# A change to a kernel

A Trainium2 kernel in Tile. Each change is traced through the code before it is run; then its result is given, and at the end why.

## The inputs

From the reference program:

~~~python
D_MODEL = 1024
BATCH = 1
SEQ = 256
DEPTH = 2
N_A_LAYERS = DEPTH // 2
N_B_LAYERS = DEPTH - N_A_LAYERS
D_FF = 2816
MOBA_HEADS = 16
MOBA_HEAD_DIM = D_MODEL // MOBA_HEADS
MOBA_BLOCK = 256
MOBA_TOPK = 3
MOBA_Q_CHUNK = 64
REL_BUCKETS = 32
REL_MAX_DIST = 128
MLA_HEADS = 16
MLA_Q_LORA = 384
MLA_KV_LORA = 256
MLA_NOPE = 64
MLA_ROPE = 32
MLA_V = 64
MLA_QK = MLA_NOPE + MLA_ROPE
ATTN_Q_BLOCK = 128
ROPE_BASE = 10000.0
EPS = 1e-6
NEG = -1e30
kernel_name = "yoco_moba_mla_macaron_adaln"
_drawn_inputs = setup_inputs
def setup_inputs(seed: int = 0) -> dict:
    key = jax.random.key(seed)
    ks = iter(jax.random.split(key, 32))
    D, F = D_MODEL, D_FF
    NA, NB = N_A_LAYERS, N_B_LAYERS
    def nrm(shape, fan_in, mult=1.0):
        return jax.random.normal(next(ks), shape, jnp.float32) * (mult * fan_in ** -0.5)
    def gain(shape):
        return 1.0 + 0.02 * jax.random.normal(next(ks), shape, jnp.float32)
    def small(shape, s=0.02):
        return s * jax.random.normal(next(ks), shape, jnp.float32)
    x = jax.random.normal(next(ks), (BATCH, SEQ, D), jnp.float32)
    c = jax.random.normal(next(ks), (BATCH, D), jnp.float32)
    offsets = jax.random.randint(next(ks), (BATCH,), 0, 1024, dtype=jnp.int32)
    positions = offsets[:, None] + jnp.arange(SEQ, dtype=jnp.int32)[None, :]
    return {
        "x": x,
        "c": c,
        "positions": positions,
        "ada_w": nrm((DEPTH, D, 9 * D), D, 0.5),
        "ada_b": small((DEPTH, 9 * D)),
        "norm_g": gain((DEPTH, 3, D)),
        "ffn_w_gate": nrm((DEPTH, 2, D, F), D),
        "ffn_w_up": nrm((DEPTH, 2, D, F), D),
        "ffn_w_down": nrm((DEPTH, 2, F, D), F),
        "rel_bias": small((REL_BUCKETS, MOBA_HEADS), 0.5),
        "moba_w_qkv": nrm((NA, D, 3 * MOBA_HEADS * MOBA_HEAD_DIM), D),
        "moba_q_g": gain((NA, MOBA_HEAD_DIM)),
        "moba_k_g": gain((NA, MOBA_HEAD_DIM)),
        "moba_w_o": nrm((NA, MOBA_HEADS * MOBA_HEAD_DIM, D), MOBA_HEADS * MOBA_HEAD_DIM),
        "kv_ada_w": nrm((D, 2 * D), D, 0.5),
        "kv_ada_b": small((2 * D,)),
        "kv_norm_g": gain((D,)),
        "w_dkv": nrm((D, MLA_KV_LORA + MLA_ROPE), D),
        "kv_a_norm_g": gain((MLA_KV_LORA,)),
        "w_uk": nrm((MLA_KV_LORA, MLA_HEADS * MLA_NOPE), MLA_KV_LORA),
        "w_uv": nrm((MLA_KV_LORA, MLA_HEADS * MLA_V), MLA_KV_LORA),
        "mla_k_g": gain((MLA_QK,)),
        "mla_w_dq": nrm((NB, D, MLA_Q_LORA), D),
        "mla_q_a_norm_g": gain((NB, MLA_Q_LORA)),
        "mla_w_uq": nrm((NB, MLA_Q_LORA, MLA_HEADS * MLA_QK), MLA_Q_LORA),
        "mla_q_g": gain((NB, MLA_QK)),
        "mla_w_o": nrm((NB, MLA_HEADS * MLA_V, D), MLA_HEADS * MLA_V),
    }
def setup_inputs(seed=0):
    import zlib
    import numpy as np
    out = dict(_drawn_inputs(seed))
    spreads = {}
    factors = {'ada_b': 2.707,
     'norm_g': 8.0,
     'moba_q_g': 8.0,
     'moba_k_g': 8.0,
     'kv_ada_b': 8.0,
     'kv_norm_g': 8.0,
     'kv_a_norm_g': 22.368,
     'mla_k_g': 23.12,
     'mla_q_a_norm_g': 8.0,
     'mla_q_g': 8.0}
    for name, (base, spread) in spreads.items():
        noise = np.random.default_rng([zlib.crc32(name.encode()), seed]).standard_normal(out[name].shape)
        drawn = base * np.exp(spread * noise) if base else spread * noise
        out[name] = __import__('jax').numpy.asarray(drawn.astype(out[name].dtype))
    for name, factor in factors.items():
        out[name] = (out[name] * factor).astype(out[name].dtype)
    return out
~~~

## The kernel

This version passes the check below. Parts that the changes do not touch are left out, as marked.

~~~python
import bisect
import heapq
import math
from contextlib import ExitStack, contextmanager
import concourse.bass as bass
import concourse.tile as tile
from concourse import mybir
from concourse.masks import make_identity
from concourse._compat import with_exitstack
F32 = mybir.dt.float32
F32R = mybir.dt.float32r
BF16 = mybir.dt.bfloat16
I32 = mybir.dt.int32
AF = mybir.ActivationFunctionType
ALU = mybir.AluOpType
AX = mybir.AxisListType
PSUM = bass.MemoryType.PSUM
DRAM = bass.MemoryType.DRAM
P = 128
D = 1024
KD = D // P
S = 256
NT = S // P
F = 2816
KF = F // P
FB = 512
MERGED = ((0, 0), (0, 1), (1, 0), (1, 1))
B1 = 6
FIRST_A = 1024
H = 16
DH = 64
GH = 4
NG = H // GH
QL = 384
KVL = 256
RO = 32
HR = RO // 2
QK = 96
EPS = 1e-6
NEG = -1e30
NB = 32
BUCKET_EDGES = [19, 21, 24, 27, 31, 35, 40, 46, 52, 59, 67, 77, 87, 99, 113]
ROPE_INV = [1.0, 0.5623413324356079, 0.3162277638912201, 0.17782793939113617,
# ... lines 44 to 50 left out
MAGIC = 12582912.0
LOOK = 1
LAG = 11
SIDE_TO = 6
ROPE_AT = 9
HOOKS = (3, 7)
CHAIN = 4.5
T_WAIT = 5.6
TQ_WAIT = 5.4
TK_WAIT = 4.6
S_WAIT = 2.4
PT_WAIT = 5.0
AV_WAIT = 2.6
LAT_WAIT = 5.0
G_WAIT = 2.6
BIAS_WAIT = 3.0
MOBA_PACE = 98.0
FFN_PACE = 172.0
NORMS = [(0, 0), (0, 1), (0, 2), (1, 0), (1, 1), (1, 2), "kv"]
NK = KD * len(NORMS)
def vectors():
    for layer in range(2):
        for sub in range(3):
            if (layer, sub) == (1, 1):
                yield "kv", 0
                yield "kv", 1
            for i in range(3):
                yield (layer, sub), i
# ... lines 79 to 114 left out
def lay_out(v):
    import numpy as np
    def tiled(w, kt):
        return w.reshape(kt, P, -1).transpose(1, 0, 2).reshape(-1)
    out = {"w": np.concatenate([
        tiled(np.concatenate([v[n][at][k0 * P:(k0 + kt) * P, c:c + cols] for n, at, c in parts], axis=1), kt)
        for parts, k0, kt, cols in weight_tiles()])}
# ... lines 122 to 124 left out
    mats, cols, rows = [], np.zeros((P, 3, NK), np.float32), []
# ... lines 126 to 135 left out
    gains = np.concatenate([v["norm_g"].reshape(6 * KD, P), v["kv_norm_g"].reshape(KD, P)])
# ... lines 137 to 139 left out
    more = [v["c"].reshape(KD, P).T, pos.view(np.float32).reshape(NT, P).T]
    for n in ("moba_q_g", "moba_k_g"):
        more.append(np.tile(v[n][0], 2)[:, None])
    for g in (v["mla_q_g"][0], v["mla_k_g"]):
        more += [np.concatenate([g[:DH], np.ones(P - DH, np.float32)])[:, None], np.tile(g[None, DH:], (P, 1))]
# ... lines 145 to 148 left out
    out["tab"] = np.concatenate([*[np.tile(x, (4, 1)) for x in (table[1:], table[:-1], end)], *keys], axis=1)
# ... lines 150 to 152 left out
def bcast_row(ap, n, parts=P):
    return bass.AP(tensor=ap.tensor, offset=ap.offset, ap=[[0, parts], [1, n]])
WAKE = 100.0
SWITCH = 95.0
COLD = 5600.0
TABLE = 1280.0
RATE = 330.0
FIRST_RATE = 405.0
FLIGHT = 8
HELD = 40e3
SOON = 600.0
MARGIN = 400.0
GATE_MARGIN = 3000.0
ROUND_OF_ORDER = 4
ENGINES = ("PE", "DVE", "Activation", "Pool", "SP")
def elements(ap):
    return math.prod(c for _, c in ap.ap[1:])
def duration(i, aps):
    kind, e = type(i).__name__, i.engine.name
    n = max([elements(x) for x in aps] or [0])
    if kind == "InstDMACopy":
        return (700.0 if e == "Pool" else 330.0), 0.0
    if e == "PE":
        if kind != "InstMatmult":
            return 12.0, 12.0
        cols, dt = elements(aps[-1]), i.ins[0].dtype
        if i.is_transpose:
            c = 109.0
        elif dt == F32R:
            c = max(256, cols) / 2.4 + 13.3
        elif dt == F32:
            c = 114.0 if aps[-1].ap[0][1] == DH else 2 * max(112.0, cols / 1.2 + 2.5)
        else:
            c = max(29.0, cols / 2.4 + 7.0)
        return c, c + 165.0
    psum = any(x.tensor.space == PSUM for x in aps)
    if e == "DVE":
        if kind == "InstTensorScalarPtr":
            full = len([x for x in aps if elements(x) == n]) > 2
            d = 205.0 + (1.05 if full else 0.54) * n if n > 8 else 155.0
            if aps[-1].tensor.dtype == mybir.dt.bfloat16 and n > 8:
                d = 267.0 + 0.42 * n
        elif kind == "InstTensorCopy":
# ... lines 196 to 198 left out
        else:
            d = 155.0 + 1.09 * n if kind in ("InstISA", "InstCustomDveAnt") else 150.0 + 1.045 * n
        return max(d - 83.0, 40.0), d
    if e == "Activation":
        d = (165.0 if psum else 195.0) + 0.845 * n + 95.0 * (len(aps) - 2) + 15.0 * (len(i.outs) > 1)
        return d - 110.0, d
    if e == "Pool":
# ... lines 206 to 211 left out
class Order:
    def __init__(self, nc, tc, rank, held, late, anchor):
        self.tc, self.rank, self.held = tc, rank, held
        self.tiles = {t.name: t for t in tc.info.tiles}
        self.ins, self.pre, self.aps = [], [], []
        self.uses, self.opened = {}, {}
        closed, seen, masks = [], {}, {}
        for i in nc.cur_bb.bb.instructions:
            kind = type(i).__name__
            if kind == "BassTilePoolBoundary":
                if i.op == "release":
                    closed.append(i.bass_pool_name)
                else:
                    self.opened[i.bass_pool_name] = list(closed)
            elif kind != "InstRegisterMove":
                self.add(i, seen, masks)
        n = len(self.ins)
        self.eng = [i.engine.name for i in self.ins]
        self.dma = [type(i).__name__ == "InstDMACopy" for i in self.ins]
        self.cost = [duration(i, a) for i, a in zip(self.ins, self.aps)]
        self.table = [{"Silu": "s", "Sin": "s", "Exp": "e"}.get(str(getattr(i, "func", "")).rsplit(".", 1)[-1])
                      if e == "Activation" else None for i, e in zip(self.ins, self.eng)]
        self.succ, self.after = [[] for _ in range(n)], [[] for _ in range(n)]
        self.npre = [len(p) for p in self.pre]
        for j, p in enumerate(self.pre):
            for i in p:
                self.succ[i].append(j)
        index = {i.name: k for k, i in enumerate(self.ins)}
# ... lines 240 to 264 left out
    def add(self, i, seen, masks):
        me, pre, aps = len(self.ins), set(), []
        for out, xs in ((False, i.ins), (True, i.outs)):
            for ap in [x.bass_ap for x in xs if getattr(x, "bass_ap", None) is not None]:
                aps.append(ap)
                t = self.tiles.get(ap.tensor.name)
                if t is None:
                    continue
                if t.space == DRAM:
                    p0, m = ap.offset, 1
                    p1 = p0 + sum(abs(s) * (c - 1) for s, c in ap.ap) + 1
                elif t.space == PSUM:
                    p0, p1, m = 0, P, 1
                else:
                    size = math.prod(ap.tensor.shape[1:])
                    p0 = ap.offset // size
                    p1 = p0 + ap.ap[0][1]
                    key = ap.offset % size, tuple(tuple(d) for d in ap.ap[1:])
                    if key not in masks:
                        m = 1 << key[0]
                        for step, count in reversed(key[1]):
                            one = m
                            for j in range(1, count if step else 1):
                                m |= one << (step * j)
                        masks[key] = m
                    m = masks[key]
                mine = seen.setdefault(t.name, [])
                for j, w, q0, q1, m2 in mine:
                    if (w or out or t.space == PSUM) and j != me and q0 < p1 and p0 < q1 and m & m2:
                        pre.add(j)
                if out:
                    mine[:] = [u for u in mine if not (p0 <= u[2] and u[3] <= p1 and u[4] | m == m)]
                mine.append((me, out, p0, p1, m))
                us = self.uses.setdefault(t.name, [])
                if us[-1:] != [me]:
                    us.append(me)
        self.ins.append(i)
        self.pre.append(pre)
        self.aps.append(aps)
    def transfer(self, k):
        a, o = self.aps[k][0], self.aps[k][-1]
        run = 4 * min(x.ap[-1][1] if x.ap[-1][0] == 1 else 1 for x in (a, o))
        eff = 1.0 if run >= 1024 else 0.93 if run >= 512 else 0.5 if run >= 128 else 0.03
        return 4 * elements(o) * o.ap[0][1] / (RATE * eff)
    def needs(self, pe_time):
        need = [1e12] * len(self.ins)
        for k in range(len(self.ins) - 1, -1, -1):
            then = [need[s] for s in self.succ[k]]
            then += [need[self.uses[self.next_tile[t]][0]] for t in self.tiles_of[k] if t in self.next_tile]
            d = min(then) - WAKE if then else 1e12
            d -= 2200.0 + self.transfer(k) if self.dma[k] else self.cost[k][1]
            if self.eng[k] == "PE" and not (type(self.ins[k]).__name__ == "InstMatmult" and self.ins[k].is_transpose):
                d = min(d, pe_time[k])
            need[k] = min([d] + [need[s] - 1.0 for s in self.after[k]])
# ... lines 319 to 327 left out
        at = dict.fromkeys(self.rings, 0)
# ... lines 329 to 347 left out
        def consider(k):
            r = ready[k]
            for t in self.tiles_of[k]:
                if t not in granted:
                    waiting.setdefault(t, []).append(k)
                    if t not in asked:
                        asked[t] = True
                        grant(self.ring[t])
                    return
                r = max(r, granted[t] + (WAKE if granted[t] else 0.0))
            r = ready[k] = max(r, self.held.get(self.ins[k].name, 0.0))
            heapq.heappush(known[self.eng[k]], (r, k))
# ... lines 360 to 466 left out
    def apply(self):
        info = mybir.DependencyInfo(mybir.DependencyClass.NoSync, mybir.DependencyReason.DATA)
        for ks in self.work_out()[1].values():
            for a, b in zip(ks, ks[1:]):
                self.tc.add_manual_dep(self.ins[b], self.ins[a].name, info, reason="order")
@with_exitstack
def trunk(ctx: ExitStack, tc: tile.TileContext, a: dict, out: bass.AP):
    nc = tc.nc
    cp = ctx.enter_context(tc.tile_pool(name="cp", bufs=1))
    rawp = ctx.enter_context(tc.tile_pool(name="rawp", bufs=3))
    splitp = ctx.enter_context(tc.tile_pool(name="splitp", bufs=8))
    adap = ctx.enter_context(tc.tile_pool(name="adap", bufs=3))
    modp = ctx.enter_context(tc.tile_pool(name="modp", bufs=2))
    hp = ctx.enter_context(tc.tile_pool(name="hp", bufs=1))
    tp = ctx.enter_context(tc.tile_pool(name="tp", bufs=2))
    sp = ctx.enter_context(tc.tile_pool(name="sp", bufs=8))
    dp = ctx.enter_context(tc.tile_pool(name="dp", bufs=1, space=DRAM))
    ps_mm = ctx.enter_context(tc.tile_pool(name="ps_mm", bufs=4, space=PSUM))
    ps_tr = ctx.enter_context(tc.tile_pool(name="ps_tr", bufs=3, space=PSUM))
    ps_ada = ctx.enter_context(tc.tile_pool(name="ps_ada", bufs=1, space=PSUM))
    uid = [0]
    def nm(s):
        uid[0] += 1
        return f"{s}_{uid[0]}"
# ... lines 491 to 494 left out
    def later(us, fn):
        uid[0] += 1
        bisect.insort(pend, (clock[0] + us, uid[0], fn))
    def run_next():
        assert pend
        was, busy[0] = busy[0], True
        pend.pop(0)[2]()
        busy[0] = was
    def until(cond):
        while not cond():
            run_next()
    def pe(us):
        clock[0] += us
        if busy[0]:
            return
        while pend and pend[0][0] <= clock[0]:
            run_next()
        while pace[0] and clock[0] >= pace[1]:
            pace[1] += pace[0]
            ada(1)
    def drain():
        while pend:
            run_next()
    first_rank, held, late, last_ffn = {}, {}, set(), []
    @contextmanager
    def noted(names):
        n = len(nc.cur_bb.bb.instructions)
        yield
        names.update(i.name for i in nc.cur_bb.bb.instructions[n:])
    @contextmanager
    def ranked(j):
        names = set()
        with noted(names):
            yield
        first_rank.update((n, j) for n in names)
    ident = cp.tile([P, P], F32, name="ident")
    make_identity(nc, ident)
    ones_r = cp.tile([P, P], F32R, name="ones_r")
    ones = ones_r.bitcast(F32)
    nc.vector.memset(ones, 1.0)
    ident_b = cp.tile([P, P], BF16, name="ident_b")
    nc.vector.tensor_copy(ident_b, ident)
    mhalf = cp.tile([P, 8], F32, name="mhalf")
    nc.vector.memset(mhalf, -0.5)
    xs = [cp.tile([P, D], F32, name=f"x{t}") for t in range(NT)]
    pos_f = a["positions"].rearrange("o s -> (o s)")
    all_cols = cp.tile([P, 3 * NK + KD + NT + 4 + 2 * RO], F32, name="cols")
# ... lines 542 to 546 left out
    cols, cact = all_cols[:, :3 * NK].rearrange("p (i c) -> p i c", i=3), places["c"]
    m_cols = cp.tile([P, 2, NK], F32, name="m_cols")
    c_b = cp.tile([P, D], F32, name="c_b")
    def split(src, n):
        hi = splitp.tile([P, n], F32R, tag="hi", name=nm("hi"))
        lo = splitp.tile([P, n], F32R, tag="lo", name=nm("lo"))
        nc.scalar.activation(hi, src, AF.Copy)
        nc.vector.tensor_tensor(lo, src, hi.bitcast(F32), op=ALU.subtract)
        return hi, lo
    def col_slice(i, key, k0=0, n=KD):
        c0 = NORMS.index(key) * KD + k0
        return (m_cols if i < 2 else cols)[:, i, c0:c0 + n]
    def column(key, i, k, wt):
        c = NORMS.index(key) * KD + k
        nc.vector.tensor_tensor_reduce(wt, wt, c_b, 1.0, cols[:, i, c:c + 1], op0=ALU.mult, op1=ALU.add,
                                       accum_out=m_cols[:, i, c:c + 1])
    def scale_col(key, k0=0, n=KD):
        s = col_slice(1, key, k0, n)
        nc.vector.scalar_tensor_tensor(s, s, 1.0, col_slice(2, key, k0, n), op0=ALU.add, op1=ALU.mult)
    mods = {}
    ready = set()
    def mod(*key):
        until(lambda: key in ready)
        return mods.get(key)
    def ada_tile(j, k):
        wt = adap.tile([P, D], F32, tag="adaw", name=nm("adaw"))
        nc.sync.dma_start(wt, a["ada"][j, k])
        return wt
    def ada_cols(j, key, i):
        for k in range(KD):
            column(key, i, k, ada_tile(j, k))
            if k < KD - 1:
                yield
        if i:
            scale_col(key)
        ready.add((key, ("sh", "sc")[i]))
        yield
    def ada_gate(j, key, row):
        for k in range(KD):
            with noted(late if key == (1, 2) else set()):
                if k == 0:
                    acc = adap.tile([P, D], F32, tag="acc", name=nm("acc"), bufs=1)
# ... lines 589 to 594 left out
        t = mods[key, "g"] = modp.tile([P, D], F32, tag="gate", name=nm("gate"))
        def sums():
            for hh in range(2):
                pt = ps_ada.tile([P, 512], F32, tag="ada", name=nm("adaps"))
                sl = slice(hh * 512, (hh + 1) * 512)
                nc.tensor.matmul(pt, ones_r, ahi[:, sl], start=True, stop=False)
                nc.tensor.matmul(pt, ones_r, alo[:, sl], start=False, stop=True)
                pe(0.44)
                nc.scalar.activation(t[:, sl], pt, AF.Copy, scale=1.0 if key[1] == 1 else 0.5)
            ready.add((key, "g"))
        later(3.0, sums)
        yield
    def ada_stream():
        row = 0
        for j, (key, i) in enumerate(vectors()):
            if i == 2:
                yield from ada_gate(j, key, row)
                row += 1
            elif key != (0, 0):
                yield from ada_cols(j, key, i)
    ada_it = ada_stream()
    ada_done = [0]
    def ada(n):
        for _ in range(n):
            if next(ada_it, "end") != "end":
                ada_done[0] += 1
    def ada_pace(vectors, us, wait=0.0):
        n = vectors * KD - ada_done[0]
        pace[0] = (us - wait) / n if n > 0 else None
        pace[1] = clock[0] + wait + (pace[0] or 0.0)
    def ada_until(vectors):
        pace[0] = None
        while ada_done[0] < vectors * KD:
            ada(1)
    wsrc = weight_tiles()
    wq, wpos = [], [0]
    def wload():
        parts, k0, kt, cols = next(wsrc)
        cols *= len(parts)
        raw = rawp.tile([P, kt * cols], F32, tag="raw", name=nm("raw"))
# ... lines 635 to 637 left out
        per = max(1, 1024 // cols)
# ... lines 639 to 646 left out
    def ahead(n):
        while len(wq) < n and n_tiles[0]:
            n_tiles[0] -= 1
            wq.append(wload())
    def nextw(look=LOOK):
        ahead(look + 1)
        return wq.pop(0)
    def mm3(ps, lh, ll, rh, rl, start, stop):
        nc.tensor.matmul(ps, lh, rh, start=start, stop=False)
        nc.tensor.matmul(ps, lh, rl, start=False, stop=False)
        nc.tensor.matmul(ps, ll, rh, start=False, stop=stop)
        pe(3 * max(256, rh.shape[-1]) * 0.422e-3)
    def mm_tile():
        return ps_mm.tile([P, 512], F32, tag="mm", name=nm("mm"))
    def tr_tile():
        return ps_tr.tile([P, 512], F32, tag="tr", name=nm("tr"))
    def at_tile():
        return ps_tr.tile([P, 512], F32, tag="tr", name=nm("at"))
    def split_evac(hi, lo, ps):
        nc.scalar.activation(hi, ps, AF.Copy)
        return nc.vector.tensor_tensor(lo, ps, hi.bitcast(F32), op=ALU.subtract)
    def small(shape, tag):
        return sp.tile(shape, F32, tag=tag, name=nm(tag))
    stats = {}
    def stat(t, hh, junk):
        x = xs[t][:, hh * 512:(hh + 1) * 512]
        s = small([P, 1], f"ssq{hh}")
        if hh == 0 or t:
            nc.scalar.activation(junk, x, AF.Square, scale=D ** -0.5, accum_out=s)
            nc.vector.tensor_scalar(s, s, stats[t] if hh else EPS, None, op0=ALU.add)
        else:
            nc.vector.tensor_tensor_reduce(junk, x, x, 1.0 / D, stats[t], op0=ALU.mult, op1=ALU.add, accum_out=s)
        stats[t] = s
    def rstd_of(t):
        r = small([P, 1], "rstd")
        nc.gpsimd.tensor_tensor(r, stats[t], mhalf[:, 0:1], op=ALU.pow)
        return r
    due = [0.0]
    def modulate_cols(t, r, keys, c0, n, wait):
        y = tp.tile([P, n], F32, tag="y", name=nm("y"), bufs=4)
        nc.scalar.activation(y, xs[t][:, c0:c0 + n], AF.Copy, scale=r)
        def fin():
            pt = tr_tile()[:, :n]
            for j in range(n // P):
                nc.tensor.transpose(kslice(pt, j), kslice(y, j), ident)
            pe(n // P * 0.11)
            for i, (key, h) in enumerate(keys):
                z = tp.tile([P, n], F32, tag="y", name=nm("z"), bufs=4) if i else y
                step = n if c0 or i else P
                for c in range(0, n, step):
                    modulate(pt[:, c:c + step], z[:, c:c + step], key, (c0 + c) // P, step,
                             on_vector=i > 0 or len(keys) > 1 and c0 >= 512)
                    split_h(h, c0 + c, step, z[:, c:c + step])
        due[0] = max(clock[0] + wait, due[0] + 0.01)
        later(due[0] - clock[0], fin)
    def modulate(xT, z, key, k0, n, on_vector=False):
        for j in range(n // P):
            shift, scale = [col_slice(i, key, k0 + j, 1) for i in range(2)]
            if on_vector:
                nc.vector.tensor_scalar(kslice(z, j), kslice(xT, j), scale, shift, op0=ALU.mult, op1=ALU.add)
            else:
                nc.scalar.activation(kslice(z, j), kslice(xT, j), AF.Identity,
                        scale=scale, bias=shift)
    def split_h(h, c0, n, z):
        ks = slice(c0 // P, (c0 + n) // P)
        h[2].update(range(ks.start, ks.stop))
        return split_evac(h[0][:, ks], h[1][:, ks], z.rearrange("p (k q) -> p k q", q=P))
    def modulate_T(t, keys, r, wait):
        for key, _ in keys:
            mod(key, "sc")
            mod(key, "sh")
        for c0 in range(0, D, 256):
            modulate_cols(t, r, keys, c0, 256, wait + c0 / 256)
    pair = []
    def new_h(t):
        if t == 0:
            pair[:] = [hp.tile([P, KD, 2, NT, P], F32R, tag="h", name=nm("h"))]
        return pair[0][:, :, 0, t], pair[0][:, :, 1, t], set(), pair[0]
    def hk(h, k):
        until(lambda: k in h[2])
        return h[0][:, k], h[1][:, k]
    def hk_both(h, k):
        for t in range(NT):
            until(lambda: k in h[t][2])
        both = h[0][3][:, k].rearrange("p i t q -> p (i t q)")
        return both[:, :S], both[:, S:], both
    def norm_T(t, key, *more):
        h = new_h(t)
        modulate_T(t, [(key, h), *more], rstd_of(t), CHAIN)
        return h
    def resid(t, half, ps, gate, last=False):
        cs = slice(half * 512, (half + 1) * 512)
        y = tp.tile([P, 512], F32, tag="ry", name=nm("ry"), bufs=1)
        nc.vector.tensor_tensor(y, ps, gate[:, cs], op=ALU.mult)
        nc.vector.tensor_tensor(xs[t][:, cs], xs[t][:, cs], y, op=ALU.add)
        if last:
            nc.sync.dma_start(out[0, t * P:(t + 1) * P, cs], xs[t][:, cs])
        else:
            stat(t, half, y)
    def kslice(tile_, k):
        return tile_[:, k * P:(k + 1) * P]
    def ffn(layer, idx, h, after, ada_to, start=None):
        last = (layer, idx) == (1, 1)
        with ExitStack() as st:
            gp = st.enter_context(tc.tile_pool(name=nm("gp"), bufs=1))
            gT = {}
            gq = gp
            def units(f, gate, up=None):
                g = gp.tile([P, S], F32, tag="gT", name=nm("g"), bufs=2)
# ... lines 756 to 758 left out
                else:
                    u = gp.tile([P, S], F32, tag="uT", name=nm("u"), bufs=1 if start else 2)
# ... lines 761 to 766 left out
                gh, gl = [gq.tile([P, S], F32R, tag=f"{nme}{f}", name=nm(nme)) for nme in ("gh", "gl")]
# ... lines 768 to 775 left out
            for t in range(0 if start else NT):
# ... lines 777 to 786 left out
                g = gp.tile([P, FB], F32, tag="g", name=nm("g"), bufs=2)
                nc.scalar.activation(g, acc[0], AF.Silu)
                nc.vector.tensor_tensor(g, acc[1], g, op=ALU.mult)
                def fin(t=t, g=g):
                    pt = tr_tile()
                    for j in range(FB // P):
                        nc.tensor.transpose(kslice(pt, j), kslice(g, j), ident)
                    pe(FB // P * 0.11)
                    gh, gl = [gp.tile([P, FB], F32R, tag=f"{nme}_{t}", name=nm(nme)) for nme in ("gh", "gl")]
                    split_evac(gh, gl, pt)
                    for j in range(FB // P):
                        gT[j, t] = (kslice(gh, j), kslice(gl, j))
                later(G_WAIT, fin)
            for f0 in range(B1 * P if start else FB, F, S):
                if f0 == SIDE_TO * S:
                    while start and next(side[0], "end") != "end":
                        bias_step()
                    gq = st.enter_context(tc.tile_pool(name=nm("gp"), bufs=1))
# ... lines 805 to 830 left out
            for half in range(2):
                acc = [mm_tile() for _ in range(NT)]
                wl = []
                def mms(t, k):
                    until(lambda: (k, t) in gT)
                    mm3(acc[t], *gT[k, t], *wl[k], start=k == 0, stop=k == KF - 1)
                lag = LAG if half == 1 else 0
                for k in range(KF):
                    if len(wl) <= k:
# ... lines 840 to 843 left out
                gate = mod((layer, 2 * idx), "g")
                resid(0, half, acc[0], gate, last)
                if half == 1:
                    ada_until(ada_to)
                    after(0)
                    for k in range(KF - lag, KF):
                        mms(1, k)
                resid(1, half, acc[1], gate, last)
            after(1)
    UNITS = [(0, [0, 1, 2, 3]), (1, [0, 1]), (1, [2, 3])]
    def attention(ap, g, qTs, kTs, vs, bias, oT, state, after_s=None):
        pT, ss, sms = {}, [], []
        def scores():
            until(lambda: state.get("av", 0) >= g)
            banks = []
            for t, es in UNITS:
                nk = P * (t + 1)
                ps = at_tile()
                ps3 = ps.rearrange("p (e k) -> p e k", k=nk)
                if bias is None:
                    nc.tensor.matmul(ps, ident_b, masks[t], start=True, stop=False)
                for i, e in enumerate(es):
                    nc.tensor.matmul(ps3[:, i, :], qTs(e, t), kTs(e, nk), start=bias is not None,
                                     stop=bias is not None or i == len(es) - 1)
                banks.append(ps3)
            pe(3.0)
            mxs = []
            for (t, es), ps3 in zip(UNITS, banks):
                nk = P * (t + 1)
                s3 = ap.tile([P, 512], F32, tag="w", name=nm("s"), bufs=5).rearrange("p (e k) -> p e k", k=nk)
                mx = small([P, 4], "mx")
                if bias is None:
                    nc.vector.tensor_reduce(mx[:, :len(es)], ps3, axis=AX.X, op=ALU.max, negate=True)
                else:
                    for i, e in enumerate(es):
                        s2, ps2 = [x[:, i, :].rearrange("p (b c k) -> p b c k", c=P // NB, k=NB) for x in (s3, ps3)]
                        nc.vector.tensor_tensor_reduce(s2, ps2, bias(t, e), 1.0, 3.0e38,
                                                       op0=ALU.add, op1=ALU.min, accum_out=mx[:, i:i + 1])
                ss.append(s3)
                mxs.append(mx)
            for u, (t, es) in enumerate(UNITS):
                sm = small([P, 4], "sm")
                for i in range(len(es)):
                    nc.scalar.activation(ss[u][:, i, :], (banks if bias is None else ss)[u][:, i, :], AF.Exp,
                                         bias=mxs[u][:, i:i + 1], scale=1.0 if bias is None else -1.0,
                                         accum_out=sm[:, i:i + 1])
                rs = small([P, 4], "rs")
                n = len(es)
                nc.vector.reciprocal(rs[:, :n], sm[:, :n])
                nc.vector.tensor_tensor(ss[u], ss[u], rs[:, :n, None].to_broadcast([P, n, P * (t + 1)]), op=ALU.mult)
            state["s"] = g + 1
            later(PT_WAIT, transposes)
        def transposes():
            for u, (t, es) in enumerate(UNITS):
# ... lines 898 to 901 left out
                w = ap.tile([P, 512], F32, tag="w", name=nm("pT"), bufs=5)
# ... lines 903 to 930 left out
        for half in range(2):
            for t in range(NT):
                acc[t, half] = mm_tile()
        for t, half, k0 in ((0, 0, 0), (0, 1, 0), (1, 0, 0), (0, 0, 4), (0, 1, 4), (1, 1, 0), (1, 0, 4), (1, 1, 4)):
# ... lines 935 to 942 left out
    def head_rstd(ap, src, n, d, extra=None):
        sq = ap.tile([P, 512], F32, tag="sq", name=nm("sq"), bufs=1)[:, :n]
        nc.scalar.activation(sq, src, AF.Square, scale=d ** -0.5)
        nh = n // (d if extra is None else DH)
        v, v2, r = [small([P, 2 * GH], g)[:, :nh] for g in ("hv", "hv2", "hr")]
        nc.vector.tensor_reduce(v, sq.rearrange("p (h d) -> p h d", h=nh), axis=AX.X, op=ALU.add)
        nc.vector.tensor_scalar(v2, v, EPS if extra is None else extra, None, op0=ALU.add)
        nc.gpsimd.tensor_tensor(r, v2, mhalf[:, :nh], op=ALU.pow)
        return r
    bias_d = dp.tile([3, P // NB, P, H * NB], F32, name="bias_d")
    groups = []
    def bias_steps():
        V = nc.vector
        with ExitStack() as st:
            bp = st.enter_context(tc.tile_pool(name="bp", bufs=1))
            posi = bp.tile([P, S], I32, name="posi")
            nc.sync.dma_start(posi, bcast_row(pos_f, S))
            btab = bp.tile([P, 3 * H + NT * NB], F32, name="btab")
# ... lines 961 to 964 left out
            low = bp.tile([P, NB], F32, name="low")
# ... lines 966 to 968 left out
            own = bp.tile([P, NB], F32, name="own")
            key = bp.tile([P, NT, NB], F32, name="key")
            least = bp.tile([P, 1], F32, name="least")
            posq = bp.tile([P, S], F32, name="posq")
# ... lines 973 to 977 left out
            below = bp.tile([P, NT, NB], F32, name="below")
            V.tensor_scalar(below, key, -1.0, 0.5, op0=ALU.mult, op1=ALU.add)
            yield
            pieces = [[bp.tile([P, 4, H], BF16, name=f"tab{i}{j}") for j in range(3)] for i in range(2)]
            def parts():
                blk = bp.tile([P, 4], F32, name="blk")
                V.tensor_reduce(blk, ident.rearrange("p (j b) -> p j b", b=NB), axis=AX.X, op=ALU.add)
                V.tensor_tensor(tab, prev, tab, op=ALU.subtract)
                for signs in range(2):
                    rows = bp.tile([P, 4, H], F32, tag="rows", name=nm("rows"))
# ... lines 988 to 996 left out
            def mms(kb, t, c, oh):
                pt = tr_tile()
                for i in range(8):
                    for pi in range(3):
                        nc.tensor.matmul(pt[:, i * 64:(i + 1) * 64],
                             oh[:, i, (t - kb) * P:(t - kb + 1) * P], pieces[i % 2][pi], start=pi == 0, stop=pi == 2)
                pe(0.65)
                bt = bp.tile([P, H, NB], F32, tag="bt", name=nm("bt"), bufs=3)
                nc.scalar.activation(bt, pt.rearrange("p (m h) -> p h m", h=H), AF.Copy)
                if t == kb:
                    nc.gpsimd.affine_select(bt, bt, pattern=[[0, H], [-1, NB]], compare_op=ALU.is_ge, fill=-NEG,
                                            base=-NB * c, channel_multiplier=1)
                nc.sync.dma_start(bias_d[t + kb, c], bt.rearrange("p h k -> p (h k)"))
            for kb in range(NT):
                n = P * (NT - kb)
                for c in range(4):
                    oh = bp.tile([P, 8, n], BF16, tag="oh", name=nm("oh"), bufs=3)
# ... lines 1014 to 1027 left out
    def hold(fn, until=None):
        names = set()
        with noted(names):
            fn()
        held.update((n, until or HELD) for n in names)
    def bias_step():
        if len(groups) < 2:
            hold(lambda: next(side[0], None))
        if groups:
            later(BIAS_WAIT, groups.pop(0))
    side = [bias_steps()]
    def moba(h, after):
        with ExitStack() as st:
            ap = st.enter_context(tc.tile_pool(name="moba", bufs=1))
            bg = {}
            def load_bias(g):
                bg[g] = ap.tile([P, 3, P // NB, GH * NB], F32, tag="bg", name=nm("bg"))
                cs = slice(g * GH * NB, (g + 1) * GH * NB)
                nc.gpsimd.dma_start(bg[g], bias_d[:, :, :, cs].rearrange("u c p f -> p u c f"))
            load_bias(0)
            gains = {n: places[n] for n in ("moba_q", "moba_k")}
            hold(lambda: nc.vector.tensor_scalar(gains["moba_q"], gains["moba_q"], -DH ** -0.5, None, op0=ALU.mult), 130e3)
            qz = ap.tile([P, 2, GH // 2, S], F32, name="qz")
            nc.gpsimd.memset(qz[DH:, 0], 0.0)
            nc.gpsimd.memset(qz[:DH, 1], 0.0)
            oTp = ap.tile([P, KD, 2, NT, P], F32R, name="oT")
            oT = [(oTp[:, :, 0, t], oTp[:, :, 1, t], set(), oTp) for t in range(NT)]
            state, parts, qn, v = {}, {}, {}, {}
            def wt(nme, k):
                pl = parts.setdefault(nme, [])
                if len(pl) <= k:
                    pl += nextw()
                return pl[k]
            def project(nme, t, look=None):
                ps = mm_tile()
                for k in range(KD):
                    w = wt(nme, k)
                    mm3(ps, *hk(h[t], k), *w, start=k == 0, stop=k == KD - 1)
                    if look and k == KD // 2 - 1:
                        ahead(look)
                return ps
            def qk(g, t, look=None):
                ps = project(g, t, look)
                r = head_rstd(ap, ps, 2 * GH * DH, DH)
                x = qn[g, t] = ap.tile([P, 2 * GH * DH], F32, tag="qn", name=nm("qn"), bufs=2)
                nc.vector.tensor_tensor(x.rearrange("p (h d) -> p h d", d=DH), ps.rearrange("p (h d) -> p h d", d=DH),
                                        r[:, :, None].to_broadcast([P, 2 * GH, DH]), op=ALU.mult)
                if t:
                    later(T_WAIT, lambda: to_T(g))
            def vals(g, t, look=None):
                ps = project(("v", g), t, look)
                if t == 0:
                    v[g] = v[g + 1] = ap.tile([P, NT, 512], F32, tag="v", name=nm("v"), bufs=2)
                nc.scalar.activation(v[g][:, t, :], ps, AF.Copy)
                if t:
                    state["v"] = g + 2
            def to_T(g):
                until(lambda: state.get("s", 0) >= g)
                kT = ap.tile([P, GH // 2, S], F32, tag="kT", name=nm("kT"))
                for i in range(2):
                    pt = tr_tile()
                    for t in range(NT):
                        for j in range(GH // 2):
                            nc.tensor.transpose(kslice(pt, 2 * j + t), kslice(qn[g, t], 2 * i + j), ident)
                    pv = pt.rearrange("p (j q) -> p j q", j=GH // 2)
                    if i:
                        nc.scalar.activation(kT, pv, AF.Copy, scale=gains["moba_k"])
                        continue
                    for o in range(2):
                        hd = slice(o * DH, (o + 1) * DH)
                        nc.scalar.activation(qz[hd, o], pv[hd], AF.Copy, scale=gains["moba_q"][hd])
                pe(0.9)
                attention(
                    ap, g,
                    lambda e, t: qz[:, e % 2, e // 2, t * P:(t + 1) * P],
                    lambda e, n: kT[:, e // 2, :n],
                    lambda e, kb: v[g][:, kb, (g % 2 * GH + e) * DH:(g % 2 * GH + e + 1) * DH],
                    lambda t, e: bg[g][:, t:2 * t + 1, :, e * NB:(e + 1) * NB],
                    oT, state, lambda: g + 1 < NG and load_bias(g + 1))
            for t in range(NT):
                qk(0, t)
# ... lines 1109 to 1114 left out
    def rope_tables():
        posf = cp.tile([P, NT], F32, name="posf")
        nc.vector.tensor_copy(posf, places["pos"].bitcast(I32))
        inv = cp.tile([P, HR], F32, name="inv")
        for i, vv in enumerate(ROPE_INV):
            nc.gpsimd.memset(inv[:, i:i + 1], vv)
        ang = cp.tile([P, NT, HR], F32, name="ang")
        for t in range(NT):
            nc.vector.tensor_scalar(ang[:, t, :], inv, posf[:, t:t + 1], None, op0=ALU.mult)
        kk = cp.tile([P, NT, HR], F32, name="kk")
# ... lines 1125 to 1130 left out
        for nme, off in (("sin", 0.0), ("cos", math.pi / 2)):
            t_ = cp.tile([P, NT, HR], F32, name="rt_" + nme)
            w_ = cp.tile([P, NT, HR], F32, name="rw_" + nme)
# ... lines 1134 to 1143 left out
    masks = [cp.tile([P, 4 * P], BF16, name=f"mask{t}") for t in range(NT)]
    def mla_consts():
        def cone(shape, name):
            return cp.tile(shape, F32, name=name)
# ... lines 1148 to 1166 left out
    def rope_apply(ap, dst, src, shape, CG, SG):
        n = math.prod(shape[1:])
        m1, m2 = [ap.tile([P, 256], F32, tag=g, name=nm(g), bufs=1)[:, :n] for g in ("m1", "m2")]
        if len(shape) == 4:
            m1, m2 = [m.rearrange("p (t h d) -> p t h d", t=shape[1], h=shape[2]) for m in (m1, m2)]
        nc.vector.tensor_tensor(m1, src, CG, op=ALU.mult)
        nc.vector.tensor_tensor(m2, src, SG, op=ALU.mult)
        nc.vector.tensor_tensor(dst[..., :HR], m1[..., :HR], m2[..., HR:], op=ALU.subtract)
        nc.vector.tensor_tensor(dst[..., HR:], m1[..., HR:], m2[..., :HR], op=ALU.add)
    def lat_norm_T(ap, src, n, gain, lat, t):
        y = ap.tile([P, 512], F32, tag="w", name=nm("ly"), bufs=5)[:, :n]
        s = small([P, 1], "ssq0")
        nc.scalar.activation(y, src, AF.Square, scale=n ** -0.5, accum_out=s)
# ... lines 1180 to 1184 left out
        def fin():
            pt = tr_tile()
            for j in range(n // P):
                nc.tensor.transpose(kslice(pt, j), kslice(y, j), ident)
            pe(0.11 * n // P)
            pv = pt[:, :n].rearrange("p (k q) -> p k q", q=P)
            split_evac(lat[0][:, :, t * P:(t + 1) * P], lat[1][:, :, t * P:(t + 1) * P], pv)
            lat[2].add(t)
        later(LAT_WAIT, fin)
    def mla(h, hs, after):
        with ExitStack() as st:
            ap = st.enter_context(tc.tile_pool(name="mla", bufs=2))
            def one(shape, name, dt=F32):
                return ap.tile(shape, dt, name=name, bufs=1)
            ga_kv = ap.tile([P, 2 * QL], F32, tag="qn", name="ga_kv", bufs=1)[:, :KVL]
            nc.scalar.dma_start(ga_kv, bcast_row(a["kv_a_norm_g"], KVL))
            ga_q = ap.tile([P, 2 * QL], F32, tag="kn", name="ga_q", bufs=1)[:, :QL]
# ... lines 1202 to 1205 left out
            NV = KVL + RO
            pls = [[], []]
            for t in range(NT):
                for i, (src, n) in ((1, (h, QL)), (0, (hs, NV))):
# ... lines 1210 to 1220 left out
                    junk = ap.tile([P, 256], F32, tag="m1", name=nm("kj"), bufs=1)[:, :RO]
# ... lines 1222 to 1229 left out
            state = {}
            def proj(t, src, pl_, nk, n):
                until(lambda: t in src[2])
                ps = mm_tile()
                for k in range(nk):
                    mm3(ps[:, :n], src[0][:, k, t * P:(t + 1) * P],
                        src[1][:, k, t * P:(t + 1) * P], *pl_[k],
                        start=k == 0, stop=k == nk - 1)
                return ps[:, :n]
            def heads(ps):
                return ps.rearrange("p (h d) -> p h d", h=GH)
            def to_T(g, kind, nat, gcol, then):
                dst = ap.tile([QK, GH, S], F32, tag=kind + "T", name=nm(kind + "T"))
                for t in range(NT):
                    pt = tr_tile()
                    for e in range(GH):
                        nc.tensor.transpose(pt[:QK, e * P:(e + 1) * P], nat[:, t, e, :], ident)
                    nc.scalar.activation(dst[:, :, t * P:(t + 1) * P],
                                         pt[:QK, :].rearrange("p (e q) -> p e q", q=P), AF.Copy, scale=gcol)
                pe(0.9)
                state["T" + kind] = g + 1
                then[kind] = dst
                if len(then) == 2:
                    qT, kT = then["q"], then["k"]
                    attention(ap, g, lambda e, t: qT[:, e, t * P:(t + 1) * P], lambda e, n: kT[:, e, :n],
                              lambda e, kb: vs[g][:, kb, e * DH:(e + 1) * DH], None, oT, state)
            vs = {}
            for g in range(NG):
                then = {}
                pq = nextw()
                qn = ap.tile([P, NT, GH, QK], F32, tag="qn", name=nm("qn"), bufs=1)
# ... lines 1261 to 1270 left out
                kn = ap.tile([P, NT, GH, QK], F32, tag="kn", name=nm("kn"), bufs=1)
                until(lambda: state.get("av", 0) >= g - 1)
                v = vs[g] = ap.tile([P, NT, GH * DH], F32, tag="v", name=nm("v"))
# ... lines 1274 to 1285 left out
    def first(units):
        key = (0, 0)
        n1 = 2 * B1 * P
        with ExitStack() as st:
            fp = st.enter_context(tc.tile_pool(name="fp", bufs=1))
            zeros = fp.tile([P, P], BF16, name="zeros")
            nc.vector.memset(zeros, 0.0)
            c8 = fp.tile([P, P], F32, name="c8")
            for p in (32, 64):
                nc.vector.memset(c8[p:2 * p], 0.0)
            wt = [[splitp.tile([P, D], F32, tag=g, name=nm("adaw")) for g in ("hi", "lo")] for _ in range(KD)]
            cuts = (0, FIRST_A, n1)
            raws = [rawp.tile([P, 2048], F32, tag="raw", name=nm("raw")) for _ in range(3)]
            raws += [adap.tile([P, D], F32, tag="adaw", name=nm("raw")) for _ in range(3)]
# ... lines 1300 to 1302 left out
            def load_w(k):
                for w, c, e in zip(place[k], cuts, cuts[1:]):
                    src = a["first"][k, c * P:e * P].rearrange("(p f) -> p f", p=P)
                    step = 512 if k == 0 else e - c
                    for c1 in range(0, e - c, step):
                        nc.sync.dma_start(w[:, c1:c1 + step], src[:, c1:c1 + step])
# ... lines 1309 to 1330 left out
            ps_x = [tr_tile(), ps_ada.tile([P, 512], F32, tag="ada", name=nm("tr"))]
# ... lines 1332 to 1336 left out
            for t in range(NT):
                with ranked(1):
# ... lines 1339 to 1342 left out
                    diag.append(fp.tile([P, P], F32, name=nm("diag")))
# ... lines 1344 to 1348 left out
            def transposed(k):
                xT = ps_x[k % 2][:, :S]
                with ranked(2 * k + 1):
                    for t in range(NT):
# ... lines 1353 to 1355 left out
                        if k % 2 == 0:
                            y[t] = tp.tile([P, 256], F32, tag="y", name=nm("y"), bufs=4)
# ... lines 1358 to 1363 left out
            for k in range(KD):
                with ranked(2 * k + 2):
# ... lines 1366 to 1368 left out
                    z = tp.tile([P, S], F32, tag="y", name=nm("z"), bufs=4)
# ... lines 1370 to 1374 left out
                with ranked(2 * k + 3):
                    hi, lo = [fp.tile([P, n1], F32R, tag=g, name=nm(g), bufs=2) for g in ("whi", "wlo")]
# ... lines 1377 to 1399 left out
    def norm_to(key):
        def after(t):
            hnext[t] = norm_T(t, key)
        return after
# ... lines 1404 to 1409 left out
    def q_norm(t):
        parts = [adap.tile([P, D], F32R, tag="acc" if t and g else "adaw", name=nm("hkv"), bufs=1 if t and g else 3)
                 for g in range(2)]
        hkv[t] = *[x.rearrange("p (k q) -> p k q", q=P) for x in parts], set()
        hnext[t] = norm_T(t, (1, 1), ("kv", hkv[t]))
# ... lines 1415 to 1419 left out
def kernel(**inputs):
# ... lines 1421 to 1424 left out
    arrays, aps = {}, {}
    for name, v in lay_out(inputs).items():
        v = np.ascontiguousarray(v)
        arrays[f"in_{name}_dram"] = v
        aps[name] = nc.dram_tensor(f"in_{name}_dram", v.shape, mybir.dt.from_np(v.dtype),
                                   kind="ExternalInput").ap()
    out = nc.dram_tensor("out_0_dram", (1, S, D), F32, kind="ExternalOutput").ap()
# ... lines 1432 to 1436 left out
~~~

## The check

Each version is built for the chip and then run in the instruction-level simulator with its race detector on. The run must end, and the outputs must be finite and agree with the reference within bounds. A version can fail by a data race, a semaphore race, a deadlock, NaN or inf, wrong values, a read of memory that it has not written, or a refusal by the build. The simulator fills memory that was never written with NaN and refuses most reads of bytes that still belong to an earlier tile. Tile gives a tile its slot at its first write; tiles of one tag take their slots in the order in which the code first writes them, while other ready work may be reordered; a deadlock over slots is found when the kernel is built.

## Change 1, to the kernel above

~~~diff
--- before.py
+++ after.py
@@ -181,7 +181,9 @@
         elif dt == F32R:
             c = max(256, cols) / 2.4 + 13.3
         elif dt == F32:
-            c = 114.0 if aps[-1].ap[0][1] == DH else 2 * max(112.0, cols / 1.2 + 2.5)
+            c = 2 * max(112.0, cols / 1.2 + 2.5)
+            if DH in (aps[-1].ap[0][1], aps[0].ap[0][1]):
+                c /= 2
         else:
             c = max(29.0, cols / 2.4 + 7.0)
         return c, c + 165.0
@@ -214,7 +216,7 @@
         self.tc, self.rank, self.held = tc, rank, held
         self.tiles = {t.name: t for t in tc.info.tiles}
         self.ins, self.pre, self.aps = [], [], []
-        self.uses, self.opened = {}, {}
+        self.uses, self.opened, self.halves = {}, {}, 0
         closed, seen, masks = [], {}, {}
         for i in nc.cur_bb.bb.instructions:
             kind = type(i).__name__
@@ -298,6 +300,11 @@
                 us = self.uses.setdefault(t.name, [])
                 if us[-1:] != [me]:
                     us.append(me)
+        if i.engine.name == "PE":
+            half = type(i).__name__ == "InstMatmult" and aps[0].ap[0][1] == DH
+            if half and self.halves:
+                pre.add(self.halves)
+            self.halves = me if half else 0
         self.ins.append(i)
         self.pre.append(pre)
         self.aps.append(aps)
@@ -850,9 +857,10 @@
                         mms(1, k)
                 resid(1, half, acc[1], gate, last)
             after(1)
-    UNITS = [(0, [0, 1, 2, 3]), (1, [0, 1]), (1, [2, 3])]
     def attention(ap, g, qTs, kTs, vs, bias, oT, state, after_s=None):
         pT, ss, sms = {}, [], []
+        halves = bias is not None
+        UNITS = [(0, [0, 1, 2, 3]), (1, [0, 2] if halves else [0, 1]), (1, [1, 3] if halves else [2, 3])]
         def scores():
             until(lambda: state.get("av", 0) >= g)
             banks = []
@@ -860,13 +868,16 @@
                 nk = P * (t + 1)
                 ps = at_tile()
                 ps3 = ps.rearrange("p (e k) -> p e k", k=nk)
-                if bias is None:
-                    nc.tensor.matmul(ps, ident_b, masks[t], start=True, stop=False)
+                banks.append(ps3)
+                if halves:
+                    continue
+                nc.tensor.matmul(ps, ident_b, masks[t], start=True, stop=False)
                 for i, e in enumerate(es):
-                    nc.tensor.matmul(ps3[:, i, :], qTs(e, t), kTs(e, nk), start=bias is not None,
-                                     stop=bias is not None or i == len(es) - 1)
-                banks.append(ps3)
-            pe(3.0)
+                    nc.tensor.matmul(ps3[:, i, :], qTs(e, t), kTs(e, nk), start=False, stop=i == len(es) - 1)
+            for u, e in ((0, 0), (2, 1), (0, 2), (2, 3), (1, 0), (0, 1), (1, 2), (0, 3)) if halves else ():
+                t, es = UNITS[u]
+                nc.tensor.matmul(banks[u][:, es.index(e), :], qTs(e, t), kTs(e, P * (t + 1)), start=True, stop=True)
+            pe(1.5 if halves else 3.0)
             mxs = []
             for (t, es), ps3 in zip(UNITS, banks):
                 nk = P * (t + 1)
@@ -1047,9 +1058,6 @@
             load_bias(0)
             gains = {n: places[n] for n in ("moba_q", "moba_k")}
             hold(lambda: nc.vector.tensor_scalar(gains["moba_q"], gains["moba_q"], -DH ** -0.5, None, op0=ALU.mult), 130e3)
-            qz = ap.tile([P, 2, GH // 2, S], F32, name="qz")
-            nc.gpsimd.memset(qz[DH:, 0], 0.0)
-            nc.gpsimd.memset(qz[:DH, 1], 0.0)
             oTp = ap.tile([P, KD, 2, NT, P], F32R, name="oT")
             oT = [(oTp[:, :, 0, t], oTp[:, :, 1, t], set(), oTp) for t in range(NT)]
             state, parts, qn, v = {}, {}, {}, {}
@@ -1081,26 +1089,23 @@
                 nc.scalar.activation(v[g][:, t, :], ps, AF.Copy)
                 if t:
                     state["v"] = g + 2
+            def rows(e):
+                return slice(e % 2 * DH, (e % 2 + 1) * DH)
             def to_T(g):
                 until(lambda: state.get("s", 0) >= g)
-                kT = ap.tile([P, GH // 2, S], F32, tag="kT", name=nm("kT"))
+                qT, kT = [ap.tile([P, GH // 2, S], F32, tag=x, name=nm(x)) for x in ("qT", "kT")]
                 for i in range(2):
                     pt = tr_tile()
                     for t in range(NT):
                         for j in range(GH // 2):
                             nc.tensor.transpose(kslice(pt, 2 * j + t), kslice(qn[g, t], 2 * i + j), ident)
                     pv = pt.rearrange("p (j q) -> p j q", j=GH // 2)
-                    if i:
-                        nc.scalar.activation(kT, pv, AF.Copy, scale=gains["moba_k"])
-                        continue
-                    for o in range(2):
-                        hd = slice(o * DH, (o + 1) * DH)
-                        nc.scalar.activation(qz[hd, o], pv[hd], AF.Copy, scale=gains["moba_q"][hd])
+                    nc.scalar.activation(kT if i else qT, pv, AF.Copy, scale=gains["moba_k" if i else "moba_q"])
                 pe(0.9)
                 attention(
                     ap, g,
-                    lambda e, t: qz[:, e % 2, e // 2, t * P:(t + 1) * P],
-                    lambda e, n: kT[:, e // 2, :n],
+                    lambda e, t: qT[rows(e), e // 2, t * P:(t + 1) * P],
+                    lambda e, n: kT[rows(e), e // 2, :n],
                     lambda e, kb: v[g][:, kb, (g % 2 * GH + e) * DH:(g % 2 * GH + e + 1) * DH],
                     lambda t, e: bg[g][:, t:2 * t + 1, :, e * NB:(e + 1) * NB],
                     oT, state, lambda: g + 1 < NG and load_bias(g + 1))
~~~

### Trace

1. The diff, in order.
 - `duration`: the F32 matmul cost is halved when the first input or the output has `DH` = 64 partitions. Numbers only.
 - `Order.__init__`: adds `self.halves = 0`.
 - `Order.add`: chains consecutive PE matmuls whose first input has 64 partitions, through `pre`.
 - `attention`: `UNITS` becomes local. With a bias it is (0,[0,1,2,3]), (1,[0,2]), (1,[1,3]).
 - `scores`: the bias path issues eight matmuls in a fixed order over three `tr` banks; the MLA path keeps its mask matmul.
 - `moba`: `qz` and its two Pool memsets go.
 - `to_T`: `qT` joins `kT`, one slot each; the lambdas slice 64 rows by head parity.

2. The cost hunk. For AV (output 64 partitions, 128 columns) the old value is 114; the new one is 2*max(112, 109.2)/2 = 112. For scores with K = 64 and 256 columns it is 2*215.8/2 = 215.8. Every value is positive, and `dt`, `cols` and `aps` exist at that point. These numbers change the chosen order, while the data edges still come from `add`. Whether some order makes a slot cycle depends on `work_out`, `grant` and `choose`, which are partly left out.

3. Does the `halves` chain point backward only? `self.halves` holds an earlier `me`, and `pre.add` runs before `self.pre.append(pre)`. A PE instruction that is not half resets it to 0. Index 0 would count as false, but the first PE instruction is not a MoBA score matmul: `first` and the FFN work come long before. In a score group the eight matmuls are consecutive in code, since `pe(...)` follows them all, so seven edges 0→1→…→7 arise. The edges are acyclic. `apply` turns the chosen PE order into manual dependencies, so Tile keeps it.

4. Operand values. `qn[g, t]` has 512 columns: q heads 0..3, then k heads 0..3. For i = 0, j = 1, t = 1 the transpose takes columns 128..255 (heads 2 and 3) into `kslice(pt, 3)`. Through `pv` that is j = 1, positions 128..255. So head e sits at `e // 2`, in partitions 0..63 when even and 64..127 when odd. `rows(3)` = 64..128 with `e // 2` = 1 is head 3. `kT` has the same layout. The old form used a K = 128 product with zeros in the other head's half; the new one contracts only the 64 real rows. The sums agree mathematically.

5. Gains. `scale=gains["moba_q"]` is now the full [128,1] column. `lay_out` builds it as `np.tile(v[n][0], 2)[:, None]`, so both halves carry the 64 gains, and the held multiplication by `-DH ** -0.5` covers all 128 rows. Each activation writes all [128, 2, 256] elements of `qT` or `kT`, so the removed memsets leave no unwritten row.

6. Can group g+1 overwrite `qT` while group g still reads it? The tag has one slot in pool "moba" (bufs=1). `to_T(g)` first runs `until(lambda: state.get("s", 0) >= g)`, so all scores of g−1 are already in code. The release then waits for those readers, and no reader of the old tile is issued later. For g = 0 the condition holds at once. This is the same lifetime as `kT`, closed by that `until`. Space: `qz` took 2*2*256*4 = 4096 bytes, `qT` takes 2048, so the pool shrinks.

7. Hardware form. Head 1 has `lhsT` [64, 128] and `rhs` [64, 256], both starting at partition 64; the output starts at partition 0 and is 128 wide. The Trainium skill's TensorE page takes the row position from the start of `lhsT`/`rhs`, at 0/32/64/96, and the column from the output: (64, 0) and (0, 0), both allowed. Output columns are 128 or 256 inside a 512-column bank: unit 0 has 4*128, units 1 and 2 have 2*256. Legal.

8. Do different row tiles write one bank together? The PSUM page warns that this collides or gives wrong sums, and Tile gives TensorE only queue order. The sequence, with row start and bank:
 - 0: head 0, row 0, bank u0, 128 columns
 - 1: head 1, row 64, bank u2, 256
 - 2: head 2, row 0, u0, 128
 - 3: head 3, row 64, u2, 256
 - 4: head 0, row 0, u1, 256
 - 5: head 1, row 64, u0, 128
 - 6: head 2, row 0, u1, 256
 - 7: head 3, row 64, u0, 128

 Banks u1 and u2 each see one row tile only. Bank u0 sees row 0 at 0 and 2, and row 64 at 5 and 7.

9. Can 2 and 5 overlap? Item 5 uses the same rows as item 3, which streams 256 columns and is issued after item 2, which streams 128. MATMULs start and end in program order. Item 5 cannot stream before item 3 has, so item 2 has at least 128 columns' worth of lead even if it started together with 3. Other PE work put between them only widens this. The `halves` chain prevents the bad order 2, 5, which the old bank edges alone would permit. Adjacent items always use different banks. The suspicion closes with the tuple order plus `pre.add(self.halves)`.

10. Group boundaries. Item 7 (row 64, u0) may be followed by other PE work. Transposes and projections have full 128-row operands, so they share rows with item 7. A later tile in u0's slot needs the DVE reader of u0 to finish first, so it cannot meet item 7 in flight.

11. Start flags. Each bias-path matmul is `start=True, stop=True` with its own columns. `start` clears bits, not data, and nothing accumulates later, so clearing the bank's bits harms nothing. MLA: the mask has `start=True`, the heads `start=False`, and stop falls on the last, which equals the old values for `bias is None`.

12. Slots. `at_tile()` is called for u0, u1, u2, but first writes are now u0, u2, u1. Tile gives slots at first write, and there are three `tr` slots. All of u2's matmuls (1, 3) precede u1's first (4), and none needs a reader of u1, so there is no cycle inside the group. Earlier `tr` tiles are freed by their own evacuations, none of which waits on these scores. Whether `Order` builds its rings by first use or by creation is left out; with three slots and three tiles, all older tiles leave before the group is complete in either case.

13. Consumers. `banks` is still in `UNITS` order, because `banks.append(ps3)` comes before `continue`. `es.index(e)` gives 0 for heads 0 and 1 in u1 and u2, 1 for heads 2 and 3. The DVE loop uses `bias(t, e)` with the real e, and the softmax works per position i. All 512 columns of each bank are written before reading. `transposes` iterates over `(t, es)` too; its body is partly left out, so whether it needs adjacent heads cannot be seen. `pT` being a dict suggests keys by head. Another use of the removed outer `UNITS` in an omitted line would fail the build; every printed use is inside `attention`.

14. Weighing. No printed line gives a fault. The riskiest new access is head 1's write into bank u0 from row tile 64 after head 2's from row tile 0. The issue tuple, with 256 columns of item 3 between, and the chain in `add` close it. What remains is unseen: the `transposes` body, the ring construction, and a slot cycle under new costs. The forecast is a pass.

Verdict before the run: it passes the check (chance of passing: 82 in 100).

### Result

The version failed with a data race.

~~~text
PsumBankConflict: PSUM bank conflict (core 0): PE WRITE(at_522_3049) and the earlier PE WRITE(at_522_3049) both use PSUM bank 5, partitions 0-31, and nothing orders them: the earlier instruction is PE instruction #1849 and engine PE is only synchronized with PE instructions through #1835. PSUM collision: two Tensor Engine matmuls from different row tiles (stationary operands at SBUF partitions 0 and 64, tiling mode 64x128) write the same PSUM bank quadrant (partitions 0-127 and 0-127) without ordering. The PE array runs different row tiles of one tiling mode concurrently; on trn2 this is NRT error 1004 (PSUM_COLLISION) at 4 or more fp32 columns per matmul and silently wrong sums at 1-2 columns.
Prior Instruction I-3054 :  PE Matmult out=[dt.float32@at_522_3049_set+256:[[512, 128], [1, 128]]] in=[dt.float32@kT_512_3011_set+256:[[512, 64], [1, 128]], dt.float32@qT_511_3010_set+256:[[512, 64], [1, 128]]] start_tensor_calc=True stop_tensor_calc=True tile_size=(64, 128) tile_position=(0, 0) 
Current Instruction I-3057 :  PE Matmult out=[dt.float32@at_522_3049_set+128:[[512, 128], [1, 128]]] in=[dt.float32@kT_512_3011_set+32768:[[512, 64], [1, 128]], dt.float32@qT_511_3010_set+32768:[[512, 64], [1, 128]]] start_tensor_calc=True stop_tensor_calc=True tile_size=(64, 128) tile_position=(64, 0) 
~~~

## Trying a fix

Steps 8 and 9 already found the hazard: I-3054 is item 2 (head 2, columns 256 of `at_522_3049`, row tile 0), and I-3057 is item 5 (head 1, columns 128, row tile 64). Their 256-column lead is only timing, and `pre` adds queue order; a repair needs a completion wait between the row tiles.

~~~diff
--- before.py
+++ after.py
@@ -875,22 +875,29 @@
                 for i, e in enumerate(es):
                     nc.tensor.matmul(ps3[:, i, :], qTs(e, t), kTs(e, nk), start=False, stop=i == len(es) - 1)
-            for u, e in ((0, 0), (2, 1), (0, 2), (2, 3), (1, 0), (0, 1), (1, 2), (0, 3)) if halves else ():
-                t, es = UNITS[u]
-                nc.tensor.matmul(banks[u][:, es.index(e), :], qTs(e, t), kTs(e, P * (t + 1)), start=True, stop=True)
-            pe(1.5 if halves else 3.0)
             mxs = []
-            for (t, es), ps3 in zip(UNITS, banks):
-                nk = P * (t + 1)
-                s3 = ap.tile([P, 512], F32, tag="w", name=nm("s"), bufs=5).rearrange("p (e k) -> p e k", k=nk)
-                mx = small([P, 4], "mx")
+            def evac(u, which):
+                (t, es), ps3 = UNITS[u], banks[u]
+                if len(ss) == u:
+                    ss.append(ap.tile([P, 512], F32, tag="w", name=nm("s"), bufs=5).rearrange(
+                        "p (e k) -> p e k", k=P * (t + 1)))
+                    mxs.append(small([P, 4], "mx"))
+                s3, mx = ss[u], mxs[u]
                 if bias is None:
                     nc.vector.tensor_reduce(mx[:, :len(es)], ps3, axis=AX.X, op=ALU.max, negate=True)
                 else:
                     for i, e in enumerate(es):
+                        if e not in which:
+                            continue
                         s2, ps2 = [x[:, i, :].rearrange("p (b c k) -> p b c k", c=P // NB, k=NB) for x in (s3, ps3)]
                         nc.vector.tensor_tensor_reduce(s2, ps2, bias(t, e), 1.0, 3.0e38,
                                                        op0=ALU.add, op1=ALU.min, accum_out=mx[:, i:i + 1])
-                ss.append(s3)
-                mxs.append(mx)
+            for u, e in ((0, 0), (2, 1), (0, 2), (2, 3), (1, 0), (0, 1), (1, 2), (0, 3)) if halves else ():
+                t, es = UNITS[u]
+                if (u, e) == (0, 1):
+                    evac(0, (0, 2))
+                nc.tensor.matmul(banks[u][:, es.index(e), :], qTs(e, t), kTs(e, P * (t + 1)), start=True, stop=True)
+            pe(1.5 if halves else 3.0)
+            for u, (t, es) in enumerate(UNITS):
+                evac(u, (1, 3) if halves and u == 0 else es)
             for u, (t, es) in enumerate(UNITS):
                 sm = small([P, 4], "sm")
~~~

Heads 0 and 2 are read from the shared bank by VectorE before head 1 writes it. That read waits for item 2, and item 5 waits for the read, because Tile orders two engines on one bank. Banks u1 and u2 keep one row tile each. No tile is added, and every new edge points backward in the code. The left-out scheduler and `transposes` body remain the risk. Chance of passing: 85 in 100.

The patched version passed the check.

The pass confirms that a completion wait inside bank u0 suffices; the patched version was not run on a chip. It cures the fault: items 5 to 7 follow VectorE's reads of heads 0 and 2. "Their 256-column lead" gives the width of item 3 alone: step 9 claims a lead of at least 128 columns, and items 3 and 4, 512 columns together, are issued between the pair. "A repair needs a completion wait" is too strict, since a separate bank for each row tile would also remove the fault. The `halves` edges stay, and no run shows them needed.

## Why change 1 failed

The deciding rule is on the Trainium skill's PSUM page: different row tiles may not write one bank at the same time, and software must synchronize them. Before the change, the zero-padded `qz` made every MoBA score matmul a 128-row one. Whether this pair overlaps on trn2 is not run: items 3 and 4 probably separate the streams, but such spacing is not synchronization.

The trace in hindsight. Step 8 listed the fatal pair correctly. Step 9 then closed it with "Item 5 cannot stream before item 3 has". That replaced synchronization by a timing estimate. It assumed that column counts and program order of starts and ends amount to an ordering of the writes, and that the checker would credit this.

Step 8 had itself noted that "Tile gives TensorE only queue order". `DependencyClass.NoSync` in `apply`, and the `halves` edges that feed only this ordering, show that no wait is added. Steps 9 and 14 were therefore wrong to treat the `halves` chain as closing the hazard. Step 14 also wrongly said that no printed line gives a fault. The patched version keeps the issue tuple and the chain, and differs in the VectorE reads placed between the two row tiles' writes.

To carry over. When a change splits matmuls over row tiles by operand start partition, list each PSUM bank's writers by row tile. Two row tiles of one tiling mode in one bank quadrant need a real wait or an explicit drain between their writes, or must be moved apart or together (separate banks or quadrants, or operands on one row tile); in the check, issue order, `NoSync` edges and a matmul placed between them do not order the two writes.
